# A change to a kernel

A Trainium2 kernel in raw Bass. Each change is traced through the code before it is run; then its result is given, and at the end why.

## The inputs

From the reference program:

~~~python
D_MODEL = 2048
BATCH = 1
SEQ = 256
DEPTH = 2
CHUNK = 64
Q_BLOCK = 128
HEAD_DIM = 128
EPS = 1e-6
A_HEADS = 6
A_DIM = A_HEADS * HEAD_DIM
B_HEADS = 6
B_Q_LORA = 512
B_KV_LORA = 256
B_NOPE = 128
B_ROPE = 64
B_V = 128
B_DIM = B_HEADS * B_V
ROPE_THETA = 10000.0
C_HEADS = 4
C_QK = 64
C_V = 2 * C_QK
C_DIM = C_HEADS * C_V
REL_BUCKETS = 32
REL_MAX_DIST = 128
D_MIX = A_DIM + B_DIM + C_DIM
IN_SIZES = (A_DIM, A_DIM, A_DIM, A_HEADS, A_DIM,
            B_Q_LORA, B_KV_LORA, B_ROPE, B_DIM,
            2 * C_HEADS * C_QK, 2 * C_HEADS * C_QK, C_DIM, C_DIM)
IN_OFFSETS = tuple(int(v) for v in np.cumsum(IN_SIZES)[:-1])
N_IN = int(sum(IN_SIZES))
DEPTH_2 = 1
HEAD_DIM_2 = 64
D_MIX_2 = D_MODEL
N_HEADS_A = (D_MIX_2 // 2) // HEAD_DIM_2
N_KV_A = N_HEADS_A // 4
WINDOW = 128
N_PREV_A = WINDOW // CHUNK
N_HEADS_B = (D_MIX_2 // 2) // HEAD_DIM_2
N_PREV_B = 8
REL_CLIP = 128
N_REL = 2 * REL_CLIP + 1
DA_Q = N_HEADS_A * HEAD_DIM_2
DA_KV = N_KV_A * HEAD_DIM_2
def setup_inputs(seed=0):
    out = dict(first_inputs(seed))
    for name, value in second_inputs(seed + 1).items():
        if name != "x":
            out[name + "_2"] = value
    return out
def setup_inputs(seed=0):
    import zlib
    import numpy as np
    out = dict(_drawn_inputs(seed))
    spreads = {}
    factors = {'norm_g': 3.295,
     'mla_q_norm_g': 8.0,
     'mla_kv_norm_g': 8.0,
     'lambda_q1': 4.225,
     'lambda_q2': 3.047,
     'lambda_k2': 3.991,
     'diff_subln_g': 7.998,
     'g_mix_2': 7.823,
     'sinks_a_2': 4.769,
     'rel_bias_b_2': 2.917,
     'g_out_a_2': 7.029,
     'g_out_b_2': 8.0,
     'g_ffn_2': 5.356,
     'b_router_group_2': 8.0,
     'b_router_expert_2': 6.731,
     'g_final_2': 8.435,
     'b_ada_final_2': 2.886}
    for name, (base, spread) in spreads.items():
        noise = np.random.default_rng([zlib.crc32(name.encode()), seed]).standard_normal(out[name].shape)
        drawn = base * np.exp(spread * noise) if base else spread * noise
        out[name] = __import__('jax').numpy.asarray(drawn.astype(out[name].dtype))
    for name, factor in factors.items():
        out[name] = (out[name] * factor).astype(out[name].dtype)
    return out
~~~

## The kernel

This version passes the check below. Parts that the changes do not touch are left out, as marked.

~~~python
from contextlib import ExitStack
import math
import numpy as np
import concourse.bass as bass
from concourse import mybir
F32 = mybir.dt.float32
F32R = mybir.dt.float32r
I32 = mybir.dt.int32
ALU = mybir.AluOpType
ACT = mybir.ActivationFunctionType
AX = mybir.AxisListType
P = 128
T = 256
TT = T // P
# ... lines 15 to 40 left out
    def add(self, sem, event, it=0):
# ... lines 42 to 44 left out
    def at(self, sem, event, it=0, each=1):
        return each * self.order[sem][event, it]
class Chain:
    def __init__(self, eng, sem, start=0, it=0, per_iteration=0):
        self.eng, self.sem, self.n = eng, sem, 0
        self.start, self.it, self.per = start, it, per_iteration
    def link(self, ins):
        self.n += 1
        ins.then_inc(self.sem, 1)
        self.eng.wait_ge(self.sem, self.it * self.per + (self.start + self.n))
# ... lines 55 to 61 left out
def over_rms(pool, chain, sums, pair, mean, half, out):
    chain.link(pool.tensor_tensor(pair, sums[:, :, 0:2], sums[:, :, 2:4], ALU.add))
# ... lines 64 to 153 left out
def first_parameters(norm_g, qn_g, kvn_g, b_forget, lams, subln_g, w_in):
# ... lines 155 to 158 left out
    for l in range(DEPTH):
# ... lines 160 to 165 left out
        lam_init = 0.8 - 0.6 * math.exp(-0.3 * l)
# ... lines 167 to 170 left out
def with_followers(pieces, followers, tail):
    steps, due = [], []
    for i, piece in enumerate(pieces):
# ... lines 174 to 198 left out
def layer_schedule():
# ... lines 200 to 244 left out
    at = next(n for n, s in enumerate(steps) if s[0] == "piece" and s[2:] == ("feat", "cg", 3))
# ... lines 246 to 250 left out
    need = next(n for n, s in enumerate(steps) if s[0] == "piece" and s[2:] == ("out", 0, 3))
# ... lines 252 to 256 left out
NEXT_NORM = {("out", 1, 3): [("squares", 0), ("turn_x", 0)],
             ("out", 2, 0): [("squares", 1), ("turn_x", 1), ("split_x", 0)],
             ("out", 2, 1): [("split_x", 1)],
             ("out", 3, 0): [("squares", 2), ("turn_x", 2)],
             ("out", 3, 2): [("split_x", 2)],
             ("out", 3, 3): [("split_x", 3)]}
THIS_NORM = {("tok", 0, 0): [("squares", 3), ("turn_x", 3)],
             ("tok", 0, 1): [("split_x", 4)],
             ("tok", 0, 2): [("x_rows",)]}
FIRST_STEPS = [("turn_x", 0), ("split_x", 0), ("first_split",), ("turn_x", 1), ("split_x", 1), ("split_x", 2)]
FIRST_NORM = {("tok", 0, 0): [("turn_x", 2), ("split_x", 3)],
              ("tok", 0, 1): [("turn_x", 3), ("split_x", 4), ("squares", 0), ("squares", 1), ("squares", 2),
# ... lines 269 to 289 left out
def psum_plan(flat, tally):
# ... lines 291 to 299 left out
    for l, s in flat:
        kind = s[0]
        if kind == "turn_x":
            for j in range(2):
                take(("turn_x", s[1], j), 4 + j)
# ... lines 305 to 347 left out
def first_block(nc, whole, ctx, d, x, ssq_x, ssq_g, c0, mod):
# ... lines 349 to 359 left out
    score_no = {s[1:]: n for n, s in enumerate(scores)}
    turn_no = {s[1:]: n for n, s in enumerate(turns)}
    gate_no = {g: n for n, g in enumerate(gates)}
# ... lines 363 to 371 left out
    slot = {piece: n % RAW for n, piece in enumerate(stream)}
# ... lines 373 to 432 left out
    sem = {}
# ... lines 434 to 436 left out
        sem[name] = whole.enter_context(nc.semaphore(f"b1_{name}"))
    def sb(name, shape, dt=F32):
        return ctx.enter_context(nc.sbuf_tensor(f"s1_{name}", shape, dt))
# ... lines 440 to 478 left out
    psum = [ctx.enter_context(nc.psum_tensor(f"b1_ps{b}", [P, 512], F32)) for b in range(8)]
    rel_dram = nc.dram_tensor("rel_rows_dram", [P, 4 * REL_LEN], F32, kind="Internal").ap()
    ident, ones, tri, eps = c0[:, 0:P], c0[:, P:2 * P], c0[:, 2 * P:3 * P], c0[:, 3 * P:3 * P + 1]
# ... lines 482 to 518 left out
    def full_sem(event, l):
        return sem[f"full{bank_of[event, l]}"]
    def bank_for(pe, event, l):
        b = bank_of[event, l]
        order = list(tally.order[f"full{b}"])
        n = order.index((event, l))
        if n:
            pe.wait_ge(sem[f"free{b}"], at(f"free{b}", *order[n - 1]))
        return psum[b]
# ... lines 528 to 530 left out
    def tile_ready(eng, j, l):
        for bank in range(2):
            freed(eng, ("turn_x", SPLIT_TILES[j][0] // 4, bank), l)
# ... lines 534 to 553 left out
    def _(sp):
# ... lines 555 to 573 left out
        for n, (what, g) in enumerate(stream):
# ... lines 575 to 624 left out
    def _(act):
# ... lines 626 to 628 left out
        def split_head(g):
            ring = slot["w", g]
            act.wait_ge(sem[f"raw{ring}"], at(f"raw{ring}", ("w", g), 0, 16))
            for part in range(2):
                half_split_before(act, g, part)
                cols = slice(part * HALF, (part + 1) * HALF)
                act.activation(w_head[:, g % SPLITS, cols], raw[:, ring, cols], ACT.Copy)\
                   .then_inc(sem["head_split"], 1)
        act.wait_ge(sem["par_in"], 32)
        if True:
            chain = Chain(act, sem["act_chain"])
            for l, s in flat:
# ... lines 641 to 669 left out
                elif kind == "turn_x":
# ... lines 671 to 673 left out
                    ps = full(act, ("turn_x", n, 0), l)
                    for k in range(2):
                        f = 4 * n + k
                        ins = act.activation(mixed[:, f, :], ps[:, k * T:(k + 1) * T], ACT.Copy,
                                             scale=par_of("norm_g", l, f, f + 1))
                    ins.then_inc(free_sem(("turn_x", n, 0), l), 1)
                elif kind == "split_x":
# ... lines 681 to 683 left out
                    act.activation(h_head[:, sl, :], mixed[:, sl, :], ACT.Copy).then_inc(sem["h_head"], 1)
                elif kind == "x_rows":
                    ps = full(act, s, l)
                    act.activation(rrow[:, :], ps[:, 0:T], ACT.Copy).then_inc(free_sem(s, l), 1)
                elif kind == "piece":
# ... lines 689 to 693 left out
                    if what == "tok" and s[4] == 3:
                        b = s[3]
                        for t in range(TT):
# ... lines 697 to 706 left out
                            if b == 0:
                                act.activation(cq_tok[:, t, :], ps[:, :], ACT.Copy, scale=r)
                                ins = act.activation(junk[:, 0:512], ps[:, :],
                                                     ACT.Square, scale=r, accum_out=ssq[:, 2 + t:3 + t])
                            elif b == 1:
                                act.activation(v_ab[:, t, 512:768], ps[:, 0:256], ACT.Copy, scale=r)
                                act.activation(ckv_tok[:, t, :], ps[:, 256:512], ACT.Copy, scale=r)
                                ins = act.activation(junk[:, 0:256], ps[:, 256:512], ACT.Square, scale=r,
                                                     accum_out=ssq[:, 4 + t:5 + t])
                            elif b == 2:
                                ins = act.activation(v_ab[:, t, 0:512], ps[:, :], ACT.Copy, scale=r)
                            else:
                                ins = act.activation(v_c[:, t, :], ps[:, :], ACT.Copy, scale=r)
                            ins.then_inc(free_sem(ev, l), 1)
                    elif what == "low":
                        for u in range(4):
# ... lines 723 to 726 left out
                            for dst, src, scale in low_tiles(n):
                                where = nope_q[:, dst, :] if dst < 6 else nope_k[:, dst - 6, :] if dst < 12 \
                                    else rope[:, dst - 12, :]
                                ins = act.activation(where, ps[:, src * T:(src + 1) * T], ACT.Copy,
                                                     scale=bscale if scale else 1.0)
                            ins.then_inc(free_sem(ev, l), 1)
                    elif what == "lowv":
                        full(act, ("value", "A", 5), l)
                        for u in range(4):
                            ps = full(act, ("lowv", u), l)
                            act.activation(v_ab[:, u // 2, (u % 2) * 384:(u % 2) * 384 + 384], ps[:, 0:384],
                                           ACT.Copy).then_inc(free_sem(("lowv", u), l), 1)
# ... lines 739 to 748 left out
                elif kind == "low_norm":
                    for j in range(3):
                        ps = full(act, ("low_norm", j), l)
                        for k in range(2):
                            f = 2 * j + k
                            g = par_of("qn_g", l, f, f + 1) if f < 4 else par_of("kvn_g", l, f - 4, f - 3)
                            ins = act.activation(mixed[:, f, :], ps[:, k * T:(k + 1) * T], ACT.Copy, scale=g)
                        ins.then_inc(free_sem(("low_norm", j), l), 1)
                        freed(act, ("low_norm", j), l)
                        act.activation(low_head[:, 2 * j:2 * j + 2, :], mixed[:, 2 * j:2 * j + 2, :],
                                       ACT.Copy).then_inc(sem["low_head"], 1)
# ... lines 760 to 771 left out
                elif kind == "turn":
# ... lines 773 to 777 left out
                    act.activation(p_t[:, n % 2, :], ps[:, 0:384], ACT.Copy).then_inc(free_sem(s, l), 1)
# ... lines 779 to 784 left out
                elif kind == "mixed":
# ... lines 786 to 792 left out
                    act.activation((h_head if g else low_head)[:, sl, :], mixed[:, sl, :], ACT.Copy)\
# ... lines 794 to 796 left out
    def _(pe):
# ... lines 798 to 802 left out
        if True:
            for l, s in flat:
                kind = s[0]
                if kind == "rel":
                    pe.wait_ge(sem["consts"], 16 * CONST_LOADS)
                    for n in range(4):
                        ps = bank_for(pe, ("rel", n), l)
                        pe.matmul(ps[:, 0:REL_LEN], repeated_column(rb[:, n:n + 1]), onehot, start=True, stop=True)\
                            .then_inc(full_sem(("rel", n), l), 1)
                elif kind == "turn_x":
# ... lines 813 to 818 left out
                    for j in range(2):
                        ps = bank_for(pe, ("turn_x", n, j), l)
# ... lines 821 to 824 left out
                        ins.then_inc(full_sem(("turn_x", n, j), l), 1)
                elif kind == "x_rows":
                    pe.wait_ge(sem["diag"], at("diag", "x", l))
                    ps = bank_for(pe, s, l)
                    for t in range(TT):
                        ins = pe.matmul(ps[:, t * P:(t + 1) * P], ones, diag[:, t, :], start=True, stop=True)
                    ins.then_inc(full_sem(s, l), 1)
                elif kind == "piece":
# ... lines 833 to 837 left out
                    if what in ("tok", "out"):
# ... lines 839 to 843 left out
                        for part, t in ((0, 0), (0, 1), (1, 0), (1, 1)):
                            ev = (what, n, t)
                            ps = bank_for(pe, ev, l) if g == 0 and part == 0 else psum[bank_of[ev, l]]
# ... lines 847 to 855 left out
                            if g == 3 and part:
                                ins.then_inc(full_sem(ev, l), 1)
                        if g < 3:
                            ins.then_inc(sem["used"], 1)
                    elif what == "feat":
                        ev = s[2:]
                        ps = bank_for(pe, ev, l)
# ... lines 863 to 867 left out
                        ins.then_inc(full_sem(ev, l), 1)
                    elif what == "low":
                        pe.wait_ge(sem["low_tail"], at("low_tail", 2, l))
                        for u in range(4):
                            ev = ("low", s[3], u)
                            ps = bank_for(pe, ev, l)
# ... lines 874 to 885 left out
                            ins.then_inc(full_sem(ev, l), 1)
                    elif what == "lowv":
                        halves.second(None)
                        for u in range(4):
                            t, half_no = u // 2, u % 2
                            ev = ("lowv", u)
                            ps = bank_for(pe, ev, l)
# ... lines 893 to 899 left out
                            ins.then_inc(full_sem(ev, l), 1)
                elif kind == "low_norm":
                    pe.wait_ge(sem["diag"], at("diag", "low", l))
                    for j in range(3):
                        ev = ("low_norm", j)
                        ps = bank_for(pe, ev, l)
# ... lines 906 to 913 left out
                        ins.then_inc(full_sem(ev, l), 1)
                elif kind == "forget":
                    pe.wait_ge(sem["forget_weights"], at("forget_weights", 0, l))
                    ps = bank_for(pe, s, l)
# ... lines 918 to 920 left out
                    ins.then_inc(full_sem(s, l), 1)
                elif kind == "rope":
                    j = s[1]
                    freed(pe, ("feat", "kr", 0) if j == 3 else ("low", (6 + j) // 4, (6 + j) % 4), l)
                    ps = bank_for(pe, s, l)
                    pe.matmul(ps[:, 0:T], swap, rope[:, j, :], start=True, stop=True)\
                        .then_inc(full_sem(s, l), 1)
                elif kind == "score":
                    _, name, h, j = s
                    if name == "A":
# ... lines 931 to 933 left out
                        pairs = [(qk[:, h % 2, 0, :], qk[:, h % 2, 1, :])]
                    elif name == "B":
# ... lines 936 to 938 left out
                        pairs = [(nope_q[:, h, :], nope_k[:, h, :]), (rope[r, h // 2, :], rope[r, 3, :])]
                    else:
# ... lines 941 to 943 left out
                        pairs = [(qk[r, h % 2, 0, :], qk[r, h % 2, 1, :])]
                    ps = bank_for(pe, s, l)
                    for t, out, n_keys in ((0, slice(0, P), P), (1, slice(P, 384), T)):
                        for m, (q, k) in enumerate(pairs):
                            ins = pe.matmul(ps[:, out], q[:, t * P:(t + 1) * P], k[:, 0:n_keys], start=m == 0,
                                            stop=name != "A" and m == len(pairs) - 1)
# ... lines 950 to 952 left out
                    ins.then_inc(full_sem(s, l), 1)
                elif kind == "turn":
                    pe.wait_ge(sem["probs"], at("probs", s[1:], l))
                    ps = bank_for(pe, s, l)
# ... lines 957 to 959 left out
                    ins.then_inc(full_sem(s, l), 1)
                elif kind == "value":
# ... lines 962 to 966 left out
                    ps = bank_for(pe, s, l)
                    pe.matmul(ps[:, 0:T], v[:, 0, h * P:(h + 1) * P], p[:, 0:T], start=True, stop=False,
                              skip_group_check=True)
                    pe.matmul(ps[:, P:T], v[:, 1, h * P:(h + 1) * P], p[:, T:384], start=False, stop=True,
                              skip_group_check=True).then_inc(full_sem(s, l), 1)
                elif kind == "subnorm":
                    pe.wait_ge(sem["osq"], at("osq", s[1], l))
                    ps = bank_for(pe, s, l)
                    pe.matmul(ps[:, 0:T], ones, o_c[:, 1, :], start=True, stop=True)\
                        .then_inc(full_sem(s, l), 1)
                elif kind == "ada_turn":
                    pe.wait_ge(sem["ada_done"], at("ada_done", 16 * s[1] + 15, l))
                    ps = bank_for(pe, s, l)
                    for k in range(KT):
                        ins = pe.matmul(ps[:, k:k + 1], ada_acc[:, k * P:(k + 1) * P], ones[:, 0:1], start=True, stop=True)
                    ins.then_inc(full_sem(s, l), 1)
            x_done(pe, DEPTH - 1)
    @block.vector
    def _(dve):
# ... lines 986 to 1003 left out
        if True:
            for l, s in flat:
# ... lines 1006 to 1038 left out
                elif kind == "turn_x":
                    n = s[1]
                    ps = full(dve, ("turn_x", n, 1), l)
# ... lines 1042 to 1045 left out
                    ins.then_inc(free_sem(("turn_x", n, 1), l), 1)
# ... lines 1047 to 1253 left out
TURNS_2 = {(1, 2): [("turn_x", 0)], (1, 3): [("logits", 0)], (2, 0): [("turn_x", 1)], (2, 1): [("logits", 1)],
           (3, 0): [("turn_x", 2)], (3, 1): [("logits", 2)]}
def second_schedule():
# ... lines 1257 to 1280 left out
    last = next(n for n, s in enumerate(steps) if s[0] == "piece" and s[1] == last_feature)
# ... lines 1282 to 1285 left out
    return [("norm",)] + steps + [("turn_x", 3), ("logits", 3), ("logit_turn",), ("x_rstd",)]
def router_views(late):
    return late[:, 0:576].rearrange("p (k e) -> p k e", k=KT), late[:, 576:592], late[:, 592:628]
def second_attention(nc, whole, ctx, d, x, ssq_all, c0, mod, mod_dram, shared):
# ... lines 1290 to 1296 left out
    score_no = {s[1:]: n for n, s in enumerate(scores)}
    turn_no = {s[1:]: n for n, s in enumerate(turns)}
# ... lines 1299 to 1303 left out
    for s in steps:
# ... lines 1305 to 1329 left out
        elif kind == "turn_x":
            for j in range(2):
                take(("turn_x", s[1], j), 4 + j)
# ... lines 1333 to 1370 left out
    sem = {name: whole.enter_context(nc.semaphore(f"b2_{name}"))
           for name in list(tally.order) + ["dve_chain", "pool_chain", "consts", "first_normed", "rel_in", "mod_rows",
                                            "router_in", "router_w", "router_part", "x_squared"]}
    def sb(name, shape, dt=F32):
        return ctx.enter_context(nc.sbuf_tensor(f"s2_{name}", shape, dt))
# ... lines 1376 to 1402 left out
    psum = [ctx.enter_context(nc.psum_tensor(f"b2_ps{b}", [P, 512], F32)) for b in range(8)]
    ident, ones, eps = c0[:, 0:P], c0[:, P:2 * P], c0[:, 3 * P:3 * P + 1]
# ... lines 1405 to 1423 left out
    def full_sem(event):
        return sem[f"full{bank_of[event]}"]
    def bank_for(pe, event):
        b = bank_of[event]
        order = list(tally.order[f"full{b}"])
        n = order.index((event, 0))
        if n:
            pe.wait_ge(sem[f"free{b}"], at(f"free{b}", order[n - 1][0]))
        return psum[b]
# ... lines 1433 to 1488 left out
    def _(act):
        act.preload_act_table_set(ACT_SET)
        act.wait_ge(sem["mod_rows"], 1)
        act.activation(mod_t[:, :], psum[7][:, 0:P], ACT.Copy).then_inc(sem["mod_rows"], 1)
        def split_head(i):
            act.wait_ge(sem[f"raw{i % RAW}"], at(f"raw{i % RAW}", i, 0, 16))
            for part in range(2):
                half_split_before(act, i, part)
                cols = slice(part * HALF, (part + 1) * HALF)
                act.activation(w_head[:, i % SPLITS, cols], raw[:, i % RAW, cols], ACT.Copy)\
                   .then_inc(sem["head_split"], 1)
        for s in steps:
            kind = s[0]
            if kind == "norm":
                split_head(0)
                act.wait_ge(sem["affine"], 1)
                for j in range(8):
# ... lines 1506 to 1513 left out
                    act.activation(h_head[:, 2 * j:2 * j + 2, :], mixed[:, 2 * j:2 * j + 2, :], ACT.Copy)\
                       .then_inc(sem["h_head"], 1)
            elif kind == "piece":
# ... lines 1517 to 1520 left out
                if s[2:] == ("tok", 0, 0):
                    full(act, ("norm", 7))
                    act.wait_ge(sem["rstd"], at("rstd", 0))
                    for t in range(TT):
                        act.activation(x[:, t, :], x[:, t, :], ACT.Copy, scale=rstd[:, 2 + t:3 + t])\
                           .then_inc(sem["first_normed"], 1)
                if s[2:] == ("va", 1):
                    for t in range(TT):
                        ps = full(act, ("va", t))
                        act.activation(v[:, t, 0:256], ps[:, 0:256], ACT.Copy).then_inc(free_sem(("va", t)), 1)
                elif what == "tok" and s[4] == 3:
                    for t in range(TT):
# ... lines 1533 to 1535 left out
                        act.activation(v[:, t, lo:lo + 512], ps[:, :], ACT.Copy).then_inc(free_sem(ev), 1)
                elif what == "feat":
# ... lines 1538 to 1544 left out
                    act.activation(dst[:, t % 2, :], ps[:, 0:T], ACT.Copy,
                                   scale=0.125 if name[0] == "q" else 1.0).then_inc(free_sem(ev), 1)
            elif kind == "score":
# ... lines 1548 to 1550 left out
                if name == "A":
# ... lines 1552 to 1556 left out
                    act.activation(slope_bias[:, sl, :], band, ACT.Copy, scale=-slope).then_inc(sem["slope"], 1)
# ... lines 1558 to 1565 left out
            elif kind == "turn":
# ... lines 1567 to 1570 left out
                act.activation(p_t[:, n % 4, :], ps[:, 0:384], ACT.Copy).then_inc(free_sem(s), 1)
            elif kind == "value":
                _, name, t = s
                ps = full(act, s)
                act.activation(mixed[:, t + (8 if name == "B" else 0), :], ps[:, 0:T], ACT.Copy)\
# ... lines 1576 to 1599 left out
            elif kind == "logits" and s[1] == 3:
                ps = full(act, ("logits",))
                act.activation(q_sb[0:36, 0, :], ps[0:36, 0:T], ACT.Copy).then_inc(free_sem(("logits",)), 1)
            elif kind == "turn_x":
                n = s[1]
                ps = full(act, ("turn_x", n, 0))
                act.activation(h_t[:, 4 * n:4 * n + 2, :].rearrange("p k c -> p (k c)"), ps[:, :], ACT.Copy)\
                   .then_inc(free_sem(("turn_x", n, 0)), 1)
            elif kind == "mixed":
# ... lines 1609 to 1612 left out
                act.activation(h_head[:, 4 * g:4 * g + 4, :], mixed[:, 4 * g:4 * g + 4, :], ACT.Copy)\
                   .then_inc(sem["m_head"], 1)
    @block.tensor
    def _(pe):
# ... lines 1617 to 1621 left out
        for s in steps:
            kind = s[0]
            if kind == "norm":
                pe.wait_ge(sem["diag"], 1)
                for j in range(8):
                    ps = bank_for(pe, ("norm", j))
# ... lines 1628 to 1632 left out
                    ins.then_inc(full_sem(("norm", j)), 1)
            elif kind == "piece":
# ... lines 1635 to 1640 left out
                if what == "feat":
                    ev = s[2:]
                    ps = bank_for(pe, ev)
# ... lines 1644 to 1648 left out
                    ins.then_inc(full_sem(ev), 1)
                else:
# ... lines 1651 to 1656 left out
                    for part, t in ((0, 0), (0, 1), (1, 0), (1, 1)):
                        ev = ("va", t) if what == "va" else (what, s[3], t)
                        ps = bank_for(pe, ev) if g == 0 and part == 0 else psum[bank_of[ev]]
# ... lines 1660 to 1667 left out
                        if g == last and part:
                            ins.then_inc(full_sem(ev), 1)
                    if g < last:
                        ins.then_inc(sem["used"], 1)
            elif kind == "score":
# ... lines 1673 to 1683 left out
                ps = bank_for(pe, s)
                pe.matmul(ps[:, 0:P], q[:, 0:P], k[:, 0:P], start=True, stop=True)
                pe.matmul(ps[:, P:384], q[:, P:T], k[:, :], start=True, stop=True).then_inc(full_sem(s), 1)
            elif kind == "turn":
                pe.wait_ge(sem["probs"], at("probs", s[1:]))
                ps = bank_for(pe, s)
                sl = score_no[s[1:]] % 2
                for c in range(3):
                    ins = pe.transpose(ps[:, c * P:(c + 1) * P], s_buf[:, sl, c * P:(c + 1) * P], ident)
                ins.then_inc(full_sem(s), 1)
            elif kind == "value":
                _, name, t = s
                for j in range(2):
                    freed(pe, ("turn", name, t, j))
                if t == 0:
                    freed(pe, ("va", 1) if name == "A" else ("tok", 1, 1))
                ps = bank_for(pe, s)
                for j in range(2):
                    head = second_head(t, j) // 4 if name == "A" else 4 + 2 * t + j
                    cols = slice(64 * head, 64 * head + 64)
                    rows = slice(64 * j, 64 * j + 64)
                    p = p_t[:, turn_no[(name, t, j)] % 4, :]
                    pe.matmul(ps[rows, 0:T], v[:, 0, cols], p[:, 0:T], start=True, stop=False,
                              skip_group_check=True)
                    ins = pe.matmul(ps[rows, P:T], v[:, 1, cols], p[:, T:384], start=False, stop=True,
                                    skip_group_check=True)
                ins.then_inc(full_sem(s), 1)
            elif kind == "onorm":
                pe.wait_ge(sem["osq"], at("osq", s[1]))
                ps = bank_for(pe, s)
                for k in range(8):
                    ins = pe.matmul(ps[:, 0:T], ones, squares[:, k, :], start=k == 0, stop=k == 7)
                ins.then_inc(full_sem(s), 1)
            elif kind == "router_shift":
                pe.wait_ge(sem["router_part"], 1)
                ps = bank_for(pe, s)
# ... lines 1720 to 1734 stand in the diff
                    pe.wait_ge(sem["router_w"], 1)
                for j in range(2):
                    freed(pe, ("turn_x", n, j))
                ps = bank_for(pe, ("logits",)) if n == 0 else psum[bank_of["logits",]]
                for k in range(4 * n, 4 * n + 4):
                    ins = pe.matmul(ps[0:36, 0:T], w_r[:, k, :], h_t[:, k, :], start=k == 0, stop=k == KT - 1)
                if n == 3:
                    ins.then_inc(full_sem(("logits",)), 1)
            elif kind == "logit_turn":
                freed(pe, ("logits",))
                ps = bank_for(pe, s)
                for t in range(TT):
                    ins = pe.transpose(ps[:, 64 * t:64 * t + 36], q_sb[0:36, 0, t * P:(t + 1) * P], ident[0:36, 0:36])
                ins.then_inc(full_sem(s), 1)
    @block.vector
    def _(dve):
        chain = Chain(dve, sem["dve_chain"])
        def split_tail(i):
            for part in range(2):
                dve.wait_ge(sem["head_split"], at("head_split", (i, part)))
                half_split_before(dve, i, part)
                cols = slice(part * HALF, (part + 1) * HALF)
                dve.tensor_tensor(w_tail[:, i % SPLITS, cols], raw[:, i % RAW, cols],
                                  w_head[:, i % SPLITS, cols].bitcast(F32), ALU.subtract)\
                   .then_inc(sem["tail_split"], 1)
        for s in steps:
            kind = s[0]
            if kind == "norm":
                dve.wait_ge(sem["consts"], 32)
                dve.scalar_tensor_tensor(out=gain[:, :], in0=scale, scalar=1.0, in1=g_mix, op0=ALU.add,
                                         op1=ALU.mult).then_inc(sem["affine"], 1)
                dve.wait_ge(sem["affine"], 1)
                dve.wait_ge(sem["rstd"], at("rstd", 0))
                for t in range(TT):
# ... lines 1769 to 1860 left out
            elif kind == "turn_x":
                n = s[1]
                ps = full(dve, ("turn_x", n, 1))
                dve.tensor_copy(h_t[:, 4 * n + 2:4 * n + 4, :].rearrange("p k c -> p (k c)"), ps[:, :])\
                   .then_inc(free_sem(("turn_x", n, 1)), 1)
# ... lines 1866 to 1874 left out
            elif kind == "mixed":
                g = s[1]
                dve.wait_ge(sem["m_head"], at("m_head", g))
                sl = slice(4 * g, 4 * g + 4)
                dve.tensor_tensor(h_tail[:, sl, :], mixed[:, sl, :], h_head[:, sl, :].bitcast(F32),
                                  ALU.subtract).then_inc(sem["m_tail"], 1)
GROUPS, PER_GROUP, EXPERTS, D_EXPERT = 4, 8, 32, 512
FT = D_EXPERT // P
PICKED = 2 * T
WINDOW = 64
CROWD = WINDOW
SLOTS = PICKED + WINDOW
PIECES_E = 4
TAIL_AT = {1: 1, 3: 2, 7: 3}
PART_BANKS = ((0, 1, 2, 3), (6, 7, 4, 5))
def experts(nc, whole, ctx, d, x, ssq_x, c0, mod, mod_dram, out, shared):
    sem_names = ["consts", "squared", "rstd", "affine", "read_a", "read_v", "dense_row", "dense_h", "exp_in", "exp", "pairs", "sums", "sums_read", "starts", "x_head", "x_tail", "picks",
                 "gathered", "window", "used", "gate_exp", "hidden", "turned", "hidden_t", "y_half",
                 "weights_t", "y_scaled", "part", "x_added", "out_ready", "stored", "rows", "dve_chain", "pool_chain"]
    sem = {n: whole.enter_context(nc.semaphore(f"b3_{n}")) for n in sem_names}
    arrived = [whole.enter_context(nc.semaphore(f"b3_arrived{n}")) for n in range(4)]
    second_half = [whole.enter_context(nc.semaphore(f"b3_second_half{odd}")) for odd in range(2)]
    def sb(name, shape, dt=F32):
        return ctx.enter_context(nc.sbuf_tensor(f"s3_{name}", shape, dt))
    raw = sb("raw", [P, 8, CHUNK_ELEMS])
    down = sb("down", [P, FT, CHUNK_ELEMS])
    picked = sb("picked", [P, KT, SLOTS])
    pick = sb("pick", [P, TT, PICKED], F32R)
    weigh = sb("weigh", [P, TT, SLOTS])
    window = sb("window", [P, KT, WINDOW])
    places = sb("places", [P, PICKED])[:, :]
    diag = sb("diag", [P, 2, P])
    ssq_pair = sb("ssq_pair", [P, TT, 2])
    ssq = sb("ssq", [P, 4])
    rstd = sb("rstd", [P, 4])
# ... lines 1910 to 1915 stand in the diff
    most_i = sb("most_i", [P, 1], I32)
    most = sb("most", [P, 1])
    own = sb("own", [P, EXPERTS])
    hidden = sb("hidden", [P, 2, T])
    hidden_t = diag
    weigh_w = sb("weigh_w", [P, TT, P])
    weigh_t = sb("weigh_t", [P, T])
    gate_row = sb("gate_row", [P, 2, 512])
    y = sb("y", [P, 2, 512])
    second_place = y[:, 0, :]
    with ExitStack() as passing:
        x_head, x_tail = (passing.enter_context(nc.sbuf_tensor(f"s3_{name}", [P, TT, D], F32R))
                          for name in ("x_head", "x_tail"))
    with ExitStack() as passing:
        h_t = passing.enter_context(nc.sbuf_tensor("s3_h_t", [P, KT, T], F32))
    spare = sb("spare", [P, FT, CHUNK_ELEMS])
    ring = [raw[:, 0:4, :], raw[:, 4:8, :], down[:, :, :], spare[:, :, :]]
    psum = ctx.enter_context(nc.psum_tensor("b3_ps", [P, 8, 512], F32))
    ident, ones = c0[:, 0:P], c0[:, P:2 * P]
    c3 = shared["early"][:, 628:N_LATE]
    strict = c3[:, 0:P]
    count_up = c3[:, P:P + 64].rearrange("p (t e) -> p t e", t=TT)
    strict_e = c3[0:EXPERTS, P + 64:P + 97]
    place = c3[:, P + 97:P + 98]
    gain, rstd3, logit = shared["gain3"], shared["rstd3"], shared["logit"]
    shift = mod[:, 3, :]
    x_tiles = x[:, :, :].rearrange("p t (k f) -> p t k f", k=KT)
    picked_flat = picked[:, :, :].rearrange("p k s -> p (k s)")
    raw_flat = raw[:, :, :].rearrange("p c n -> p (c n)")
    dense_acc = picked_flat[:, 0:TT * D].rearrange("p (t n) -> p t n", t=TT)
    dense_act = picked_flat[:, TT * D:TT * D + 2 * FT * T].rearrange("p (a n) -> p a n", a=2)
    rows = raw_flat[:, 0:4 * D].rearrange("p (a n) -> p a n", a=4)
    scratch = down
    w_gate, w_up, w_down = d["w_gate"], d["w_up"], d["w_down"]
    def load_expert_piece(sp, e, c, j=0):
# ... lines 1951 to 1982 left out
            sp.wait_ge(sem["gathered"], KT)
            for c in range(PIECES_E):
                if c:
                    sp.wait_ge(sem["used"], min(c, 2))
                load_expert_piece(sp, 1, c, 1)
            with sp.Fori(0, EXPERTS // 4 - 1) as four:
                for j in range(4):
                    for c in range(PIECES_E):
                        sp.wait_ge(sem["used"], four * (4 * PIECES_E) + (PIECES_E * (j + 1) + min(c, 2)))
                        load_expert_piece(sp, four * 4 + (j + 2), c, j + 2)
            for e in (EXPERTS - 2, EXPERTS - 1):
                for c in range(PIECES_E):
                    sp.wait_ge(sem["used"], PIECES_E * (e - 1) + min(c, 2))
                    load_expert_piece(sp, e, c, e)
            sp.wait_ge(sem["used"], PIECES_E * (EXPERTS - 1))
        for n, row in ((2, mod_dram[7:8, :]), (1, mod_dram[6:7, :])):
            sp.dma_start(rows[:, n, :], row.to_broadcast([P, D])).then_inc(sem["rows"], 16)
        for n in range(2 * TT):
            t, cols = n // 2, slice((n % 2) * 1024, (n % 2 + 1) * 1024)
            sp.wait_ge(sem["out_ready"], n + 1)
            sp.dma_start(out[t * P:(t + 1) * P, cols], scratch[:, 2 + t, cols]).then_inc(sem["stored"], 16)
        sp.wait_ge(sem["stored"], 16 * 2 * TT)
    @block.gpsimd
    def _(pool):
        pool.memset(half[:, :], -0.5).then_inc(sem["pool_chain"], 1)
        pool.memset(picked[:, :, PICKED:SLOTS], 0.0).then_inc(sem["pool_chain"], 1)
        pool.memset(weigh[:, :, PICKED:SLOTS], 0.0).then_inc(sem["pool_chain"], 1)
        chain = Chain(pool, sem["pool_chain"], 3)
        pool.wait_ge(sem["squared"], 1)
        over_rms(pool, chain, ssq_x, ssq_pair[:, :, :], ssq[:, 2:4], half[:, 2:4], rstd[:, 2:4])\
            .then_inc(sem["rstd"], 1)
    @block.scalar
    def _(act):
        act.preload_act_table_set(ACT_SET)
# ... lines 2017 to 2022 stand in the diff
        act.activation(r[:, 3, 0:8], r[:, 2, 0:8], ACT.Exp).then_inc(sem["exp"], 1)
        act.wait_ge(sem["exp_in"], 2)
        act.activation(rs[:, 5, :], rs[:, 4, :], ACT.Exp).then_inc(sem["exp"], 1)
        act.wait_ge(sem["picks"], 1)
        many = crowded(act)
        for m in range(0, KT, 2):
            act.wait_ge(sem["gathered"], m + 1)
            act.activation(picked[:, m, 0:PICKED], psum[:, m % 4, :], ACT.Identity,
                           scale=gain[:, m:m + 1], bias=shift[:, m:m + 1]).then_inc(sem["read_a"], 1)
        with act.If(many):
            with act.Fori(0, EXPERTS) as e:
                act.wait_ge(sem["turned"], e + 1)
                act.activation(dense_act[:, 0, :].rearrange("p (b n) -> p b n", b=2), psum[:, 0:2, :],
                               ACT.Exp, scale=-1.0).then_inc(sem["gate_exp"], 1)
            act.wait_ge(sem["part"], 8)
            for t in range(TT):
                for n in range(4):
                    ins = squares(t, n)
            ins.then_inc(sem["squared"], 1)
        with act.Else():
            with act.Fori(0, EXPERTS) as e:
                act.wait_ge(sem["used"], e * PIECES_E + 1)
                act.activation(hidden[:, 0, :], psum[:, 0, 0:T], ACT.Exp, scale=-1.0)\
                   .then_inc(sem["gate_exp"], 1)
                act.wait_ge(sem["turned"], e * 2 + 1)
                act.activation(weigh_t[:, :], psum[:, 2, 0:T], ACT.Copy, scale=own[:, bass.ds(e, 1)])\
                   .then_inc(sem["weights_t"], 1)
                act.wait_ge(sem["turned"], e * 2 + 2)
                act.activation(hidden_t[:, :, :].rearrange("p a c -> p (a c)"), psum[:, 3, 0:2 * P], ACT.Copy)\
                   .then_inc(sem["hidden_t"], 1)
            for t in range(TT):
                for n in range(4):
                    if n % 2 == 0:
                        act.wait_ge(sem["x_added"], 4 * (EXPERTS - 1) + (2 * t + n // 2 + 1))
                    ins = squares(t, n)
            ins.then_inc(sem["squared"], 1)
# ... lines 2059 to 2072 stand in the diff
        pe.wait_ge(sem["picks"], 1)
        for k in range(KT):
            if k % 4 == 0:
                pe.wait_ge(sem["x_tail"], TT * (k // 4 + 1))
            if k >= 4:
                pe.wait_ge(sem["read_a" if k % 2 == 0 else "read_v"], k // 2 - 1)
            for t in range(TT):
                pe.matmul(psum[:, k % 4, :], x_head[:, t, k * P:(k + 1) * P], pick[:, t, :], start=t == 0,
                          stop=False)
                ins = pe.matmul(psum[:, k % 4, :], x_tail[:, t, k * P:(k + 1) * P], pick[:, t, :], start=False,
                                stop=t == 1)
            ins.then_inc(sem["gathered"], 1)
        pe.wait_ge(sem["read_a"], 8)
        pe.wait_ge(sem["read_v"], 8)
        with pe.If(few):
            with pe.Fori(0, EXPERTS // 4) as four:
                for j in range(4):
                    def of(each, n):
                        return four * (4 * each) + (j * each + n)
                    wide, down_j = (ring[3 * j % 4], ring[(3 * j + 1) % 4]), ring[(3 * j + 2) % 4]
                    pe.wait_ge(sem["window"], of(1, 1))
                    for c in range(8):
                        if c % 4 == 0:
                            pe.wait_ge(arrived[(3 * j + c // 4) % 4], four * 48 + ((3 * j + c // 4) // 4 * 16 + 16))
                        for k in range(4):
                            for h in range(2):
                                ins = pe.matmul(psum[64 * h:64 * h + 64, c // 4, 0:T], window[:, 4 * (c % 4) + k, :],
                                                wide[c // 4][:, c % 4, k * 512 + h * T:k * 512 + h * T + T],
                                                start=c % 4 == 0 and k == 0, stop=c % 4 == 3 and k == 3,
                                                skip_group_check=True)
                        if c % 4 == 3:
                            ins.then_inc(sem["used"], 1)
                    pe.wait_ge(sem["picks"], 2)
                    for t in range(TT):
                        ins = pe.transpose(psum[:, 2, t * P:(t + 1) * P], weigh_w[:, t, :], ident)
# ... lines 2108 to 2156 left out
                ins.then_inc(sem["turned"], 1)
                pe.wait_ge(sem["hidden"], e + 1)
                for t in range(TT):
                    pe.wait_ge(sem["x_added"], e * 2 + (t + 2))
                    for n in range(4):
                        for m_ in range(FT):
                            ins = pe.matmul(psum[:, 4 + n, :], dense_act[:, 1, m_ * T + t * P:m_ * T + t * P + P],
                                            down[:, m_, n * 512:(n + 1) * 512], start=m_ == 0, stop=m_ == FT - 1)
                    ins.then_inc(sem["y_scaled"], 1)
    @block.vector
    def _(dve):
        chain = Chain(dve, sem["dve_chain"])
        link = chain.link
        def x_tails(t, c):
            dve.wait_ge(sem["x_head"], t + 1)
            cols = slice(512 * c, 512 * c + 512)
            dve.scalar_tensor_tensor(out=x_tail[:, t, cols], in0=x[:, t, cols], scalar=rstd3[:, t:t + 1],
                                     in1=x_head[:, t, cols].bitcast(F32), op0=ALU.mult, op1=ALU.subtract)\
               .then_inc(sem["x_tail"], 1)
        def r3(n, w=32):
            return r[:, n, 0:TT * w].rearrange("p (t e) -> p t e", t=TT)
        def first_largest(values, w, best, cand, found):
            link(dve.tensor_reduce(best, values, AX.X, ALU.max))
            link(dve.tensor_tensor(cand, values, repeated(best, w), ALU.is_equal))
            link(dve.scalar_tensor_tensor(out=cand, in0=cand, scalar=-1000.0, in1=count_up[:, :, 0:w],
                                          op0=ALU.mult, op1=ALU.add))
            link(dve.tensor_reduce(rs[:, 11, :], cand, AX.X, ALU.min))
            link(dve.tensor_tensor(found, cand, repeated(rs[:, 11, :], w), ALU.is_equal))
        gl, el = (logit[:, n, 0:TT * w].rearrange("p (t e) -> p t e", t=TT) for n, w in ((0, 4), (1, 32)))
        first_largest(gl, 4, rs[:, 0, :], r3(4, 4), r3(5, 4))
        dve.tensor_tensor(r3(2, 4), gl, repeated(rs[:, 0, :], 4), ALU.subtract).then_inc(sem["exp_in"], 1)
        link(dve.tensor_scalar(r3(5, 4), r3(5, 4), -MASKED, MASKED, ALU.mult, ALU.add))
        e4 = logit[:, 1, :].rearrange("p (a b) -> p a b", b=PER_GROUP)
        link(dve.tensor_tensor(e4, e4, repeated(r[:, 5, 0:8], PER_GROUP), ALU.add))
# ... lines 2191 to 2201 stand in the diff
        link(dve.tensor_tensor(rs[:, 8, :], rs[:, 7, :], rs[:, 5, :], ALU.mult))
        for t in range(TT):
            sl = slice(32 * t, 32 * t + 32)
            link(dve.tensor_scalar(r[:, 10, sl], r[:, 6, sl], rs[:, 7, t:t + 1], None, ALU.mult))
            link(dve.scalar_tensor_tensor(out=r[:, 11, sl], in0=r[:, 7, sl], scalar=rs[:, 8, t:t + 1],
# ... lines 2207 to 2221 stand in the diff
        for n in range(2):
            link(dve.tensor_tensor(r[:, 4, :], r[:, 6 + n, :], r[:, 8, :], ALU.mult))
            link(dve.tensor_reduce(rs[:, 9 + n, :], r3(4), AX.X, ALU.add))
        for t in range(TT):
            link(dve.tensor_scalar(second_place, places, rs[:, 9, t:t + 1], None, ALU.is_equal))
            ins = dve.scalar_tensor_tensor(out=pick[:, t, :], in0=places, scalar=rs[:, 10, t:t + 1],
                                           in1=second_place, op0=ALU.is_equal, op1=ALU.add)
# ... lines 2229 to 2234 stand in the diff
                for t in range(TT):
                    x_tails(t, TAIL_AT[m])
            dve.wait_ge(sem["gathered"], m + 1)
            dve.tensor_scalar(picked[:, m, 0:PICKED], psum[:, m % 4, :], gain[:, m:m + 1],
                              shift[:, m:m + 1], ALU.mult, ALU.add).then_inc(sem["read_v"], 1)
        dve.wait_ge(sem["read_a"], 8)
        dve.wait_ge(sem["read_v"], 8)
        dve.tensor_copy(window[:, :, :], picked[:, :, 0:WINDOW]).then_inc(sem["window"], 1)
        with dve.If(many):
            dve.wait_ge(sem["window"], 1)
            dve.wait_ge(sem["pool_chain"], 3)
            for t in range(TT):
                ins = dve.tensor_scalar(diag[:, t, :], ident, rstd3[:, t:t + 1], None, ALU.mult)
            ins.then_inc(sem["dense_h"], 1)
            dve.wait_ge(sem["dense_row"], 1)
            for k in range(KT):
                ins = dve.tensor_scalar(h_t[:, k, :], psum[:, k // 2, (k % 2) * T:(k % 2 + 1) * T], gain[:, k:k + 1],
                                        shift[:, k:k + 1], ALU.mult, ALU.add)
            ins.then_inc(sem["dense_h"], 1)
            dve.memset(picked_flat[:, 0:TT * D], 0.0).then_inc(sem["x_added"], 2)
            dve.wait_ge(sem["x_added"], 2)
            d_e = dense_act[:, 0, :].rearrange("p (b n) -> p b n", b=2)
            d_a = dense_act[:, 1, :].rearrange("p (b n) -> p b n", b=2)
            with dve.Fori(0, EXPERTS) as e:
                loop = Chain(dve, sem["dve_chain"], chain.n, e, 3)
                dve.wait_ge(sem["gate_exp"], e + 1)
                loop.link(dve.tensor_scalar(d_e, d_e, 1.0, None, ALU.add))
                loop.link(dve.reciprocal(d_e, d_e))
                loop.link(dve.tensor_tensor(d_e, psum[:, 0:2, :], d_e, ALU.mult))
                dve.tensor_tensor(d_a, psum[:, 2:4, :], d_e, ALU.mult).then_inc(sem["hidden"], 1)
                for t in range(TT):
                    dve.wait_ge(sem["y_scaled"], e * 2 + (t + 1))
                    acc = dense_acc[:, t, :].rearrange("p (n c) -> p n c", n=4)
                    dve.scalar_tensor_tensor(out=acc, in0=psum[:, 4:8, :],
# ... lines 2269 to 2323 left out
        for n, (t, cols) in enumerate(chunks):
# ... lines 2325 to 2327 left out
def second_weights(w_in, w_out):
# ... lines 2329 to 2336 left out
    for n, s in enumerate(pieces):
# ... lines 2338 to 2398 left out
def build(nc, d, out):
    with ExitStack() as ctx:
# ... lines 2401 to 2403 left out
        c0 = ctx.enter_context(nc.sbuf_tensor("c0_sb", [P, 3 * P + 1], F32))
# ... lines 2405 to 2415 left out
~~~

## The check

Each version is built for the chip and then run in the instruction-level simulator with its race detector on. The run must end, and the outputs must be finite and agree with the reference within bounds. A version can fail by a data race, a semaphore race, a deadlock, NaN or inf, wrong values, a read of memory that it has not written, or a refusal by the build. The simulator fills memory that was never written with NaN and refuses most reads of bytes that still belong to an earlier tile.

## Change 1, to the kernel above

~~~diff
--- before.py
+++ after.py
@@ -1720,15 +1720,15 @@
                 pe.matmul(ps[:, 0:36], ones, s_part, start=True, stop=True).then_inc(full_sem(s), 1)
             elif kind == "turn_x":
                 n = s[1]
+                banks = [bank_for(pe, ("turn_x", n, j)) for j in range(2)]
                 for t in range(TT):
                     pe.wait_ge(sem["x_added"], at("x_added", (n, t)))
-                for j in range(2):
-                    ps = bank_for(pe, ("turn_x", n, j))
-                    for k in range(2):
-                        for t in range(TT):
+                    for j, ps in enumerate(banks):
+                        for k in range(2):
                             col = k * T + t * P
                             ins = pe.transpose(ps[:, col:col + P], x_tiles[:, t, 4 * n + 2 * j + k, :], ident)
-                    ins.then_inc(full_sem(("turn_x", n, j)), 1)
+                        if t == TT - 1:
+                            ins.then_inc(full_sem(("turn_x", n, j)), 1)
             elif kind == "logits":
                 n = s[1]
                 if n == 0:
@@ -1910,6 +1910,9 @@
     half = sb("half", [P, 4])
     r = sb("r", [P, 12, 64])
     rs = sb("rs", [P, 12, 2])
+    pairs = sb("pairs", [P, 2 * 32], F32R)
+    ones_r = sb("ones_r", [P, P], F32R)
+    strict_r = sb("strict_r", [P, P], F32R)
     counts_t = sb("counts_t", [EXPERTS, P])
     starts = sb("starts", [P, EXPERTS + 1])
     starts_i = sb("starts_i", [P, EXPERTS + 1], I32)
@@ -2017,6 +2020,8 @@
         def squares(t, n):
             cols = slice(n * 512, (n + 1) * 512)
             return act.activation(scratch[:, t, cols], x[:, t, cols], ACT.Square, accum_out=ssq_x[:, t, n:n + 1])
+        act.activation(ones_r[:, :], ones, ACT.Copy).then_inc(sem["exp"], 1)
+        act.activation(strict_r[:, :], strict, ACT.Copy).then_inc(sem["exp"], 1)
         for t in range(TT):
             act.activation(x_head[:, t, :], x[:, t, :], ACT.Copy, scale=rstd3[:, t:t + 1]).then_inc(sem["x_head"], 1)
         act.wait_ge(sem["exp_in"], 1)
@@ -2059,14 +2064,15 @@
     @block.tensor
     def _(pe):
         pe.wait_ge(sem["pairs"], 1)
-        m = [r[:, 9, 32 * t:32 * t + 32] for t in range(TT)]
+        pe.wait_ge(sem["exp"], 2)
+        m = [pairs[:, 32 * t:32 * t + 32] for t in range(TT)]
         for t in range(TT):
-            pe.matmul(psum[:, 5, 0:32], ones, m[t], start=t == 0, stop=t == 1)
+            pe.matmul(psum[0:32, 5, 32:160], m[t], ones_r[:, :], start=t == 0, stop=t == 1)
         for t in range(TT):
-            pe.matmul(psum[0:32, 5, 32:160], m[t], ones, start=t == 0, stop=t == 1)
-        pe.matmul(psum[:, 5, 160:192], strict, m[0], start=True, stop=True)
-        pe.matmul(psum[:, 5, 192:224], ones, m[0], start=True, stop=False)
-        pe.matmul(psum[:, 5, 192:224], strict, m[1], start=False, stop=True).then_inc(sem["sums"], 1)
+            pe.matmul(psum[:, 5, 0:32], ones_r[:, :], m[t], start=t == 0, stop=t == 1)
+        pe.matmul(psum[:, 5, 192:224], ones_r[:, :], m[0], start=True, stop=False)
+        pe.matmul(psum[:, 5, 192:224], strict_r[:, :], m[1], start=False, stop=True)
+        pe.matmul(psum[:, 5, 160:192], strict_r[:, :], m[0], start=True, stop=True).then_inc(sem["sums"], 1)
         pe.wait_ge(sem["sums_read"], 1)
         pe.matmul(psum[:, 4, 0:33], counts_t[:, :], strict_e, start=True, stop=True).then_inc(sem["starts"], 1)
         few = most_tokens(pe) <= CROWD
@@ -2191,11 +2197,11 @@
         first_largest(el, 32, rs[:, 1, :], r3(4), r3(6))
         link(dve.scalar_tensor_tensor(out=el, in0=r3(6), scalar=MASKED, in1=el, op0=ALU.mult, op1=ALU.add))
         first_largest(el, 32, rs[:, 2, :], r3(4), r3(7))
-        dve.tensor_tensor(r3(9), r3(6), r3(7), ALU.add).then_inc(sem["pairs"], 1)
+        dve.tensor_tensor(pairs[:, :], r[:, 6, :], r[:, 7, :], ALU.add).then_inc(sem["pairs"], 1)
         dve.tensor_tensor(rs[:, 4, :], rs[:, 2, :], rs[:, 1, :], ALU.subtract).then_inc(sem["exp_in"], 1)
-        dve.wait_ge(sem["exp"], 1)
+        dve.wait_ge(sem["exp"], 3)
         link(dve.tensor_reduce(rs[:, 3, :], r3(3, 4), AX.X, ALU.add))
-        dve.wait_ge(sem["exp"], 2)
+        dve.wait_ge(sem["exp"], 4)
         link(dve.tensor_scalar(rs[:, 6, :], rs[:, 5, :], 1.0, None, ALU.add))
         link(dve.tensor_tensor(rs[:, 6, :], rs[:, 6, :], rs[:, 3, :], ALU.mult))
         link(dve.reciprocal(rs[:, 7, :], rs[:, 6, :]))
@@ -2207,15 +2213,14 @@
                                           in1=r[:, 10, sl], op0=ALU.mult, op1=ALU.add))
         x_tails(0, 0)
         dve.wait_ge(sem["sums"], 1)
+        dve.tensor_copy(counts_t[:, :], psum[0:32, 5, 32:160]).then_inc(sem["sums_read"], 1)
         link(dve.tensor_reduce(most[:, :], psum[:, 5, 0:32], AX.X, ALU.max))
         link(dve.tensor_copy(most_i[:, :], most[:, :]))
-        dve.tensor_copy(counts_t[:, :], psum[0:32, 5, 32:160]).then_inc(sem["sums_read"], 1)
         dve.tensor_scalar(own[:, :], psum[:, 5, 0:EXPERTS], place, None, ALU.is_gt)
         x_tails(1, 0)
         dve.wait_ge(sem["consts"], 48)
         dve.wait_ge(sem["starts"], 1)
         link(dve.tensor_copy(starts[:, :], psum[:, 4, 0:33]))
-        link(dve.tensor_copy(starts_i[:, :], starts[:, :]))
         for t in range(TT):
             sl = slice(32 * t, 32 * t + 32)
             link(dve.tensor_tensor(r[:, 8, sl], psum[:, 5, 160 + 32 * t:192 + 32 * t], starts[:, 0:32], ALU.add))
@@ -2229,6 +2234,7 @@
             if t == 0:
                 link(ins)
         ins.then_inc(sem["picks"], 1)
+        link(dve.tensor_copy(starts_i[:, :], starts[:, :]))
         many = crowded(dve)
         for m in range(1, KT, 2):
             if m in TAIL_AT:
~~~

### Trace

1. The hunks, in order.
 - `turn_x` on PE in the second block: both `bank_for` waits move ahead of the `x_added` waits, and the loops become t, j, k. Banks 4 and 5.
 - Three new F32R tensors: `pairs` [P,64] (256 B), `ones_r` and `strict_r` [P,128] (512 B each).
 - ACT: two Copies, each incrementing `exp`.
 - PE: extra wait `exp` >= 2, F32R operands, new order of the groups in PSUM bank 5.
 - DVE: `pairs` is written instead of `r` row 9. The `exp` waits become 3 and 4.
 - DVE: the `counts_t` copy with `sums_read` moves ahead of `most` and `most_i`. The `starts_i` copy leaves its old place.
 - DVE: the `starts_i` copy reappears after the `picks` increment.

2. `turn_x`. For n=0, PE waits for banks 4 and 5 to be free, then for `x_added` at (0,0). It transposes x tile t=0, K tiles 0..3, into columns 0 and 256 of each bank. After (0,1) it fills columns 128 and 384. n=3 does the same with K tiles 12..15. Could moving the free waits up make a cycle? Both waits already stood before the transposes on the same queue, and nothing that PE emitted between them has moved. Could a consumer see half a bank? `full_sem` is incremented only at `t == TT - 1`, k=1, the last transpose into that bank, and matmul-type instructions complete in program order. Interleaving two banks disturbs no accumulation, because transposes only overwrite. The increment counts stay one per (n,j).

3. Space. Growth is 1280 B per partition. The total of the outer tensors (`mod`, `shared`) cannot be formed from the printed lines, so no refusal is inferred.

4. New operands. `ones_r` is written from `ones` and `strict_r` from `strict`, both with F32R output on ACT, SBUF to SBUF. `pairs` is written by a DVE add of `r[:, 6, :]` and `r[:, 7, :]`, [P,64] each. Both rows were completed by linked instructions in `first_largest`. Every matmul in the bank 5 sequence now has both operands F32R. The values are 0 and 1, so reduced precision loses nothing. Is `strict` loaded when ACT starts? It lies in `shared["early"]`, the tensor whose `count_up` slice DVE reads in its first `first_largest` with no wait in this block; its load belongs to omitted code. ACT likewise reads `x` and `rstd3` there at once. No printed line makes this a fault.

5. `exp` counts. ACT is strict FIFO: ones_r makes 1, strict_r makes 2, the first Exp 3, the second Exp 4. PE needs 2, which covers both new tensors. DVE needs 3 before `r3(3,4)` and 4 before `rs[:, 5, :]`. ACT waits for `exp_in` 1 only after the two Copies, so neither wait is circular. One engine makes all the increments, in order, so no foreign increment can satisfy a wait early.

6. Bank 5 flags. The groups now run in this order: rows 0:32 columns 32:160 (start, then accumulate), columns 0:32 (start, accumulate), columns 192:224 (start, accumulate), columns 160:192 (single). Can a start clear a group still open? Each two-part group ends before the next start. As the Trainium skill's PSUM page states, start clears only the bits of the bank and not its data, so finished sums survive. The M=32 group touches quadrant 0 only. `sums` hangs on the last matmul, after all the others. Values hold.

7. The moved `sums_read`. Before the change DVE ran, in order:
 `link(dve.tensor_reduce(most...))`, `link(dve.tensor_copy(most_i...))`, then `counts_t ... .then_inc(sem["sums_read"], 1)`.
 Each link waits for completion, so `sums_read` = 1 implied that `most_i` was written. Now `counts_t` increments `sums_read` first, and the reduce and the `most_i` copy come afterwards.
 On PE: `pe.wait_ge(sem["sums_read"], 1)`, one matmul into bank 4 incrementing `starts`, then `few = most_tokens(pe) <= CROWD`. `pe.wait_ge(sem["picks"], 1)` stands only after that line.
 Question: what orders PE's read of the maximum after DVE writes `most_i`? `most_i` is the I32 form of `most`, and its only visible purpose is the register comparison. The semaphores PE has seen by then are `pairs`, `exp` 2 and `sums_read`, and all of them precede the `most_i` copy. `starts` is PE's own increment.

8. Could `most_tokens` itself contain a sufficient wait? Its body is in left-out lines. ACT puts `act.wait_ge(sem["picks"], 1)` in front of `crowded(act)`, and DVE calls `crowded(dve)` after its own links, which suggests that the callers provide the order. No name in `sem_names` marks the maximum alone. A hidden wait on `sums_read` would no longer help either. On the printed lines the PE read is unordered with the DVE write: after `sums_read`, DVE still has a 32-wide PSUM reduce and a copy to complete while PE has one small matmul to issue before the register read.

9. Does DVE's reading of bank 5 after `sums_read` collide with PE? The following PE matmul writes bank 4, and the gather into banks 0..3 waits for `picks`, so no bank conflict arises here.

10. `starts_i` after `picks`. DVE links the copy before `crowded(dve)` and everything that follows on DVE, and `starts` is not rewritten. ACT's printed code after `picks` uses no start register, nor does PE's. A reader in omitted lines that relied on `picks` cannot be excluded. The `r[:, 8, ...]` computation uses `starts`, still linked, so this move closes for the printed readers.

11. Weighing. The transposes, the F32R operands, the `exp` counts and the bank 5 flags hold. The fault is the lost order between DVE's `most_i` write and PE's `most_tokens(pe)` read, since the semaphore that carried it now fires earlier. The race detector should meet this as two unordered accesses to the same SBUF bytes. Reading the unwritten value is the secondary form. The remaining doubt is the unseen body of `most_tokens`.

Verdict before the run: it fails with a data race (chance of passing: 20 in 100).

### Result

The version failed with a data race.

~~~text
RaceCondition: Single-core race (core 0)
WRITE(s3_most_i) without proper synchronization with prior op READ(s3_most_i) which is PE_sequencer instruction #8740, but this WRITE is only synchronized with PE_sequencer instructions through #8738.
Prior Instruction I-16318 :  PE TensorLoad out=[R[PE_tmp_load_s3_most_i_16317]] in=[dt.int32@s3_most_i_set:[[1, 1], [1, 1]]] 
Current Instruction I-17175 : DVE TensorCopy wait:S[b3_dve_chain]>=28 out=[dt.int32@s3_most_i_set:[[1, 128], [1, 1]]] in=[dt.float32@s3_most_set:[[1, 128], [1, 1]]]  update:S[b3_dve_chain]++1
~~~

## Trying a fix

Step 7 found it: PE's TensorLoad I-16318, #8740, is the `most_tokens(pe)` read; DVE's write I-17175, waiting on `dve_chain` 28, is ordered only after PE's #8738. PE needs separate signals for `counts_t` and `most_i`, preserving the early `counts_t` copy.

~~~diff
--- before.py
+++ after.py
@@ -2074,6 +2074,7 @@
         pe.matmul(psum[:, 5, 192:224], strict_r[:, :], m[1], start=False, stop=True)
         pe.matmul(psum[:, 5, 160:192], strict_r[:, :], m[0], start=True, stop=True).then_inc(sem["sums"], 1)
+        pe.wait_ge(sem["pairs"], 2)
+        pe.matmul(psum[:, 4, 0:33], counts_t[:, :], strict_e, start=True, stop=True).then_inc(sem["starts"], 1)
         pe.wait_ge(sem["sums_read"], 1)
-        pe.matmul(psum[:, 4, 0:33], counts_t[:, :], strict_e, start=True, stop=True).then_inc(sem["starts"], 1)
         few = most_tokens(pe) <= CROWD
         pe.wait_ge(sem["picks"], 1)
@@ -2214,7 +2215,8 @@
         x_tails(0, 0)
         dve.wait_ge(sem["sums"], 1)
-        dve.tensor_copy(counts_t[:, :], psum[0:32, 5, 32:160]).then_inc(sem["sums_read"], 1)
+        dve.tensor_copy(counts_t[:, :], psum[0:32, 5, 32:160]).then_inc(sem["pairs"], 1)
         link(dve.tensor_reduce(most[:, :], psum[:, 5, 0:32], AX.X, ALU.max))
-        link(dve.tensor_copy(most_i[:, :], most[:, :]))
+        dve.tensor_copy(most_i[:, :], most[:, :]).then_inc(sem["sums_read"], 1)
+        dve.wait_ge(sem["sums_read"], 1)
         dve.tensor_scalar(own[:, :], psum[:, 5, 0:EXPERTS], place, None, ALU.is_gt)
         x_tails(1, 0)
~~~

PE now starts its `starts` matmul after `pairs` reaches 2 and reads the maximum after `sums_read` reaches 1, which the `most_i` copy alone raises. Both `pairs` increments come from DVE in order, and DVE still waits for its own copy. No wait is circular and no space is added. The risks are a left-out use of `pairs` and a later fault hidden by the first, such as a reader of the moved `starts_i`; both look unlikely. Chance of passing: 85 in 100.

The patched version passed the check.

The pass confirms that the separate signals order PE's register load after the `most_i` copy in the simulator; the patched version was not run on a chip. The patch cures the fault and gives up no part of the change: the early `counts_t` copy still releases PE's bank 4 matmul. No run tested any hunk alone. That no left-out line depends on the count of `pairs` remains a guess.

## Why change 1 failed

A semaphore increment vouches for the instruction that carries it and for what that instruction was ordered after, not for what its engine issues later. The two links ahead of `counts_t` used to put the `most_i` write before `sums_read`, which protected PE's register load. A chip would be exposed too: the skill's overview says the engines run in parallel and synchronize only through semaphores. PE could load a stale word and take a different branch, with wrong results or a hang; neither was run.

The trace in hindsight. The verdict before the run was right, and step 7 decided it. The result settles the doubt of step 8: the left-out body of `most_tokens` holds no wait that orders the load, and the load does read `most_i`, which step 7 had inferred from its type. Step 8's guess that callers provide the order is borne out by the repair, which places the wait on PE just before the call.

The patched version keeps the `turn_x`, F32R, `exp`, bank 5 and `starts_i` changes, so the conclusions of steps 2 to 6 and 10 are settled for the simulator. One reason in step 2 is false: "nothing that PE emitted between them has moved". Before the change, the bank 4 transposes and their `full_sem` increment stood between the two `bank_for` calls; now both calls precede them, so the wait for bank 5 comes before bank 4 is announced full. The patched version keeps that order, so it made no deadlock in the simulator.

To carry over. When an instruction that carries a semaphore increment is moved earlier on its engine, list every read and write that it used to follow and no longer does, and find, on each engine that waits for it, directly or through another engine's increment, the accesses to the same bytes (in PSUM, to the same bank and quadrant) after that wait which relied on that order and have no other, register loads hidden in helpers such as `most_tokens(pe)` included.
